# PSUM slot budget of the deferred input-norm scaling in the projection stage: how many raw accumulators wait for the row scale, and which pool holds the sum-of-squares tile

A Trainium2 kernel in Tile, reviewed for correctness before it was run.

## The reference

~~~python
import math
import jax, jax.numpy as jnp
from jax import lax
import numpy as np
D_MODEL = 1024
BATCH = 1
SEQ = 1024
DEPTH = 2
N_MEM = 256
D_MIX = D_MODEL
GROUP_WIDTH = D_MIX // 4
HEAD_DIM = 64
N_HEADS = GROUP_WIDTH // HEAD_DIM
RET_QK_DIM = HEAD_DIM // 2
RET_CHUNK = 128
RW_DECAY_LORA = 64
RW_A_LORA = 64
RW_GATE_LORA = 128
RW_DECAY_SCALE = math.exp(-0.5)
RW_GN_EPS = 64e-5
SSM_STATE = 128
SSM_GROUPS = 2
SSM_CONV = 4
SSM_CHUNK = 128
SSM_XBC = GROUP_WIDTH + 2 * SSM_GROUPS * SSM_STATE
DSA_KV_DIM = HEAD_DIM
IDX_HEADS = 4
IDX_DIM = 32
DSA_TOPK_MAX = 256
DSA_QBLOCK = 128
X_HEADS = 4
X_HEAD_DIM = D_MODEL // X_HEADS
D_FF = 2816
FFN_CONV = 3
ROPE_THETA = 10000.0
NORM_EPS = 1e-6
RET_SPLITS = (N_HEADS * RET_QK_DIM, N_HEADS * RET_QK_DIM, GROUP_WIDTH, GROUP_WIDTH)
RW_SPLITS = (GROUP_WIDTH, GROUP_WIDTH, GROUP_WIDTH, RW_DECAY_LORA, RW_A_LORA, RW_GATE_LORA)
SSM_SPLITS = (GROUP_WIDTH, SSM_XBC, N_HEADS)
DSA_SPLITS = (GROUP_WIDTH, DSA_KV_DIM, DSA_KV_DIM, IDX_HEADS * IDX_DIM, IDX_DIM, IDX_HEADS)
GROUP_COLS = (sum(RET_SPLITS), sum(RW_SPLITS), sum(SSM_SPLITS), sum(DSA_SPLITS))
N_IN = sum(GROUP_COLS)
kernel_name = "hybrid_headgroup_ret_rwkv7_ssd_dsa_block"
def split_cols(t, sizes):
    idx = [int(i) for i in np.cumsum(sizes)[:-1]]
    return jnp.split(t, idx, axis=-1)
def rms_norm(x, g, eps=NORM_EPS):
    xf = x.astype(jnp.float32)
    y = xf * lax.rsqrt(jnp.mean(xf * xf, axis=-1, keepdims=True) + eps)
    return (y * g.astype(jnp.float32)).astype(x.dtype)
def head_rms(y, eps=NORM_EPS):
    yf = y.astype(jnp.float32)
    return (yf * lax.rsqrt(jnp.mean(yf * yf, axis=-1, keepdims=True) + eps)).astype(y.dtype)
def head_layer_norm(y, eps):
    yf = y.astype(jnp.float32)
    mu = jnp.mean(yf, axis=-1, keepdims=True)
    var = jnp.mean(jnp.square(yf - mu), axis=-1, keepdims=True)
    return ((yf - mu) * lax.rsqrt(var + eps)).astype(y.dtype)
def rope(x, pos):
    half = x.shape[-1] // 2
    inv = ROPE_THETA ** (-jnp.arange(half, dtype=jnp.float32) / half)
    ang = pos.astype(jnp.float32)[:, None] * inv[None, :]
    cos = jnp.cos(ang)[:, None, :]
    sin = jnp.sin(ang)[:, None, :]
    xf = x.astype(jnp.float32)
    x1, x2 = xf[..., :half], xf[..., half:]
    return jnp.concatenate([x1 * cos - x2 * sin, x2 * cos + x1 * sin], axis=-1).astype(x.dtype)
def causal_dwconv(x, w, b):
    width, ch = w.shape
    y = lax.conv_general_dilated(x, w[:, None, :].astype(x.dtype), window_strides=(1,),
                                 padding=[(width - 1, 0)],
                                 dimension_numbers=('NWC', 'WIO', 'NWC'),
                                 feature_group_count=ch)
    return y + b.astype(x.dtype)
def token_shift_mix(f, mu):
    prev = jnp.pad(f, ((0, 0), (1, 0), (0, 0)))[:, :-1]
    return f + (prev - f) * mu
def chunked_decay_recurrence(q, k, v, log_a, chunk):
    out_dtype = v.dtype
    b, s, h, n = q.shape
    p = v.shape[-1]
    nc = s // chunk
    qc = q.astype(jnp.float32).reshape(b, nc, chunk, h, n)
    kc = k.astype(jnp.float32).reshape(b, nc, chunk, h, n)
    vc = v.astype(jnp.float32).reshape(b, nc, chunk, h, p)
    cum = jnp.cumsum(log_a.astype(jnp.float32).reshape(b, nc, chunk, h), axis=2)
    causal = jnp.tril(jnp.ones((chunk, chunk), dtype=bool))[None, None, :, :, None]
    seg = cum[:, :, :, None, :] - cum[:, :, None, :, :]
    decay = jnp.exp(jnp.where(causal, seg, -jnp.inf))
    scores = jnp.einsum('bctHn,bcsHn->bctsH', qc, kc) * decay
    y_intra = jnp.einsum('bctsH,bcsHp->bctHp', scores, vc)
    decay_to_end = jnp.exp(cum[:, :, -1:, :] - cum)
    chunk_state = jnp.einsum('bcsHn,bcsH,bcsHp->bcHnp', kc, decay_to_end, vc)
    chunk_decay = jnp.exp(cum[:, :, -1, :])
    def step(state, inp):
        cs, cd = inp
        return state * cd[:, :, None, None] + cs, state
    init = jnp.zeros((b, h, n, p), jnp.float32)
    _, prev_states = lax.scan(step, init, (jnp.moveaxis(chunk_state, 1, 0), jnp.moveaxis(chunk_decay, 1, 0)))
    prev_states = jnp.moveaxis(prev_states, 0, 1)
    y_inter = jnp.einsum('bctHn,bcHnp,bctH->bctHp', qc, prev_states, jnp.exp(cum))
    return (y_intra + y_inter).reshape(b, s, h, p).astype(out_dtype)
def retention_group(q, k, v, g, pos):
    b, s, _ = q.shape
    q = rope(q.reshape(b, s, N_HEADS, RET_QK_DIM), pos)
    k = rope(k.reshape(b, s, N_HEADS, RET_QK_DIM), pos) * (RET_QK_DIM ** -0.5)
    v = v.reshape(b, s, N_HEADS, HEAD_DIM)
    log_gamma = jnp.log(1.0 - jnp.power(2.0, -5.0 - jnp.arange(N_HEADS, dtype=jnp.float32)))
    la = jnp.broadcast_to(log_gamma, (b, s, N_HEADS))
    o = head_rms(chunked_decay_recurrence(q, k, v, la, RET_CHUNK))
    return o.reshape(b, s, GROUP_WIDTH) * jax.nn.silu(g)
def rwkv7_scan(r, w, k, v, kk, a):
    seq = [jnp.moveaxis(t.astype(jnp.float32), 1, 0) for t in (r, w, k, v, kk, a)]
    b, _, h, n = r.shape
    def step(state, inp):
        r_t, w_t, k_t, v_t, kk_t, a_t = inp
        sa = jnp.einsum('bhvk,bhk->bhv', state, -kk_t)
        state = (state * w_t[:, :, None, :] + sa[..., None] * (kk_t * a_t)[:, :, None, :]
                 + v_t[..., None] * k_t[:, :, None, :])
        return state, jnp.einsum('bhvk,bhk->bhv', state, r_t)
    init = jnp.zeros((b, h, n, n), jnp.float32)
    _, y = lax.scan(step, init, tuple(seq))
    return jnp.moveaxis(y, 0, 1).astype(r.dtype)
def rwkv7_group(r, k, v, wl, al, gl, w0, w2, a0, a2, g2, k_k, k_a, r_k, ln_w, ln_b):
    b, s, _ = r.shape
    hd = (b, s, N_HEADS, HEAD_DIM)
    log_w = -RW_DECAY_SCALE * jax.nn.sigmoid((w0 + jnp.tanh(wl) @ w2).astype(jnp.float32))
    w = jnp.exp(log_w)
    a = jax.nn.sigmoid(a0 + al @ a2)
    g = jax.nn.sigmoid(gl) @ g2
    kk = (k * k_k).reshape(hd)
    kk = kk * lax.rsqrt(jnp.sum(kk * kk, axis=-1, keepdims=True) + 1e-12)
    k = k * (1.0 + (a - 1.0) * k_a)
    rh, kh, vh = r.reshape(hd), k.reshape(hd), v.reshape(hd)
    y = rwkv7_scan(rh, w.reshape(hd), kh, vh, kk, a.reshape(hd))
    y = head_layer_norm(y, RW_GN_EPS).reshape(b, s, GROUP_WIDTH) * ln_w + ln_b
    bonus = (jnp.sum(rh * kh * r_k, axis=-1, keepdims=True) * vh).reshape(b, s, GROUP_WIDTH)
    return (y + bonus) * g
def ssd_group(z, xbc, dt, conv_w, conv_b, dt_bias, a_log, d_skip, norm_w):
    b, s, _ = z.shape
    xbc = jax.nn.silu(causal_dwconv(xbc, conv_w, conv_b))
    xs, bm, cm = split_cols(xbc, (GROUP_WIDTH, SSM_GROUPS * SSM_STATE, SSM_GROUPS * SSM_STATE))
    xs = xs.reshape(b, s, N_HEADS, HEAD_DIM)
    rep = N_HEADS // SSM_GROUPS
    bm = jnp.repeat(bm.reshape(b, s, SSM_GROUPS, SSM_STATE), rep, axis=2)
    cm = jnp.repeat(cm.reshape(b, s, SSM_GROUPS, SSM_STATE), rep, axis=2)
    dt = jax.nn.softplus((dt + dt_bias).astype(jnp.float32))
    a = -jnp.exp(a_log.astype(jnp.float32))
    y = chunked_decay_recurrence(cm, bm, xs * dt[..., None].astype(xs.dtype), dt * a, SSM_CHUNK)
    y = y + xs * d_skip[:, None]
    y = y.reshape(b, s, GROUP_WIDTH) * jax.nn.silu(z)
    return rms_norm(y, norm_w)
def dsa_group(q, k, v, iq, ik, iw, idx_k_norm, pos):
    b, s, _ = q.shape
    q = rope(q.reshape(b, s, N_HEADS, HEAD_DIM), pos)
    k = rope(k[:, :, None, :], pos)[:, :, 0]
    iq = rope(iq.reshape(b, s, IDX_HEADS, IDX_DIM), pos)
    ik = rope(rms_norm(ik, idx_k_norm)[:, :, None, :], pos)[:, :, 0]
    iw = iw * (IDX_HEADS ** -0.5 * IDX_DIM ** -0.5)
    topk = min(DSA_TOPK_MAX, s // 4)
    nb = s // DSA_QBLOCK
    scale = HEAD_DIM ** -0.5
    def to_blocks(t):
        return jnp.moveaxis(t.reshape((b, nb, DSA_QBLOCK) + t.shape[2:]), 1, 0)
    def block(args):
        q_b, iq_b, iw_b, t_b = args
        rel = jax.nn.relu(jnp.einsum('bqhd,bsd->bqhs', iq_b, ik))
        score = jnp.einsum('bqhs,bqh->bqs', rel, iw_b).astype(jnp.float32)
        causal = pos[None, :] <= t_b[:, None]
        score = jnp.where(causal[None], score, -jnp.inf)
        _, sel = lax.top_k(score, topk)
        k_sel = jax.vmap(lambda kb, ib: kb[ib])(k, sel)
        v_sel = jax.vmap(lambda vb, ib: vb[ib])(v, sel)
        logits = jnp.einsum('bqhd,bqkd->bqhk', q_b, k_sel).astype(jnp.float32) * scale
        valid = (sel <= t_b[None, :, None])[:, :, None, :]
        logits = jnp.where(valid, logits, -jnp.inf)
        p = jax.nn.softmax(logits, axis=-1).astype(v_sel.dtype)
        return jnp.einsum('bqhk,bqkd->bqhd', p, v_sel)
    out = lax.map(block, (to_blocks(q), to_blocks(iq), to_blocks(iw), pos.reshape(nb, DSA_QBLOCK)))
    return jnp.moveaxis(out, 0, 1).reshape(b, s, GROUP_WIDTH)
def cross_attention(h, memn, wq, wk, wv, wo):
    b, s, _ = h.shape
    m = memn.shape[1]
    q = (h @ wq).reshape(b, s, X_HEADS, X_HEAD_DIM)
    k = (memn @ wk).reshape(b, m, X_HEADS, X_HEAD_DIM)
    v = (memn @ wv).reshape(b, m, X_HEADS, X_HEAD_DIM)
    logits = jnp.einsum('bshd,bmhd->bhsm', q, k).astype(jnp.float32) * (X_HEAD_DIM ** -0.5)
    p = jax.nn.softmax(logits, axis=-1).astype(v.dtype)
    o = jnp.einsum('bhsm,bmhd->bshd', p, v).reshape(b, s, D_MODEL)
    return o @ wo
def conv_glu(h, w_up, conv_w, conv_b, w_down):
    gate, val = jnp.split(h @ w_up, 2, axis=-1)
    gate = jax.nn.silu(causal_dwconv(gate, conv_w, conv_b))
    return (gate * val) @ w_down
def setup_inputs(seed: int = 0) -> dict:
    key = jax.random.key(seed)
    ks = iter(jax.random.split(key, 48))
    L = DEPTH
    f32 = jnp.float32
    def nrm(shape, scale):
        return jax.random.normal(next(ks), shape, f32) * scale
    def gain(shape):
        return 1.0 + nrm(shape, 0.05)
    dt0 = jnp.exp(jax.random.uniform(next(ks), (L, N_HEADS), f32, math.log(1e-3), math.log(1e-1)))
    return {
        "x": nrm((BATCH, SEQ, D_MODEL), 1.0),
        "mem": nrm((BATCH, N_MEM, D_MODEL), 1.0),
        "norm_mix": gain((L, D_MODEL)),
        "w_in": nrm((L, D_MODEL, N_IN), D_MODEL ** -0.5),
        "rwkv_mu": jax.random.uniform(next(ks), (L, GROUP_COLS[1]), f32, 0.0, 1.0),
        "rwkv_w0": nrm((L, GROUP_WIDTH), 1.0) - 1.0,
        "rwkv_w2": nrm((L, RW_DECAY_LORA, GROUP_WIDTH), 0.5 * RW_DECAY_LORA ** -0.5),
        "rwkv_a0": nrm((L, GROUP_WIDTH), 0.1),
        "rwkv_a2": nrm((L, RW_A_LORA, GROUP_WIDTH), RW_A_LORA ** -0.5),
        "rwkv_g2": nrm((L, RW_GATE_LORA, GROUP_WIDTH), RW_GATE_LORA ** -0.5),
        "rwkv_k_k": 0.85 + nrm((L, GROUP_WIDTH), 0.05),
        "rwkv_k_a": gain((L, GROUP_WIDTH)),
        "rwkv_r_k": nrm((L, N_HEADS, HEAD_DIM), 0.1),
        "rwkv_ln_w": gain((L, GROUP_WIDTH)),
        "rwkv_ln_b": nrm((L, GROUP_WIDTH), 0.02),
        "ssm_conv_w": nrm((L, SSM_CONV, SSM_XBC), SSM_CONV ** -0.5),
        "ssm_conv_b": nrm((L, SSM_XBC), 0.02),
        "ssm_dt_bias": dt0 + jnp.log(-jnp.expm1(-dt0)),
        "ssm_a_log": jnp.log(jax.random.uniform(next(ks), (L, N_HEADS), f32, 1.0, 16.0)),
        "ssm_d": gain((L, N_HEADS)),
        "ssm_norm": gain((L, GROUP_WIDTH)),
        "idx_k_norm": gain((L, IDX_DIM)),
        "w_out": nrm((L, D_MIX, D_MODEL), D_MIX ** -0.5),
        "norm_cross": gain((L, D_MODEL)),
        "norm_mem": gain((L, D_MODEL)),
        "wq_x": nrm((L, D_MODEL, D_MODEL), D_MODEL ** -0.5),
        "wk_x": nrm((L, D_MODEL, D_MODEL), D_MODEL ** -0.5),
        "wv_x": nrm((L, D_MODEL, D_MODEL), D_MODEL ** -0.5),
        "wo_x": nrm((L, D_MODEL, D_MODEL), D_MODEL ** -0.5),
        "norm_ffn": gain((L, D_MODEL)),
        "w_up": nrm((L, D_MODEL, 2 * D_FF), D_MODEL ** -0.5),
        "ffn_conv_w": nrm((L, FFN_CONV, D_FF), FFN_CONV ** -0.5),
        "ffn_conv_b": nrm((L, D_FF), 0.02),
        "w_down": nrm((L, D_FF, D_MODEL), D_FF ** -0.5),
        "norm_final": gain((D_MODEL,)),
    }
def reference(x, mem, norm_mix, w_in, rwkv_mu, rwkv_w0, rwkv_w2, rwkv_a0, rwkv_a2, rwkv_g2,
              rwkv_k_k, rwkv_k_a, rwkv_r_k, rwkv_ln_w, rwkv_ln_b, ssm_conv_w, ssm_conv_b,
              ssm_dt_bias, ssm_a_log, ssm_d, ssm_norm, idx_k_norm, w_out, norm_cross, norm_mem,
              wq_x, wk_x, wv_x, wo_x, norm_ffn, w_up, ffn_conv_w, ffn_conv_b, w_down, norm_final):
    s = x.shape[1]
    pos = jnp.arange(s, dtype=jnp.int32)
    h = x
    for l in range(DEPTH):
        hn = rms_norm(h, norm_mix[l])
        proj = hn @ w_in[l]
        ret_p, rw_p, ssm_p, dsa_p = split_cols(proj, GROUP_COLS)
        rq, rk, rv, rg = split_cols(ret_p, RET_SPLITS)
        o_ret = retention_group(rq, rk, rv, rg, pos)
        rw_p = token_shift_mix(rw_p, rwkv_mu[l])
        wr, wk, wv, wwl, wal, wgl = split_cols(rw_p, RW_SPLITS)
        o_rw = rwkv7_group(wr, wk, wv, wwl, wal, wgl, rwkv_w0[l], rwkv_w2[l], rwkv_a0[l], rwkv_a2[l],
                           rwkv_g2[l], rwkv_k_k[l], rwkv_k_a[l], rwkv_r_k[l], rwkv_ln_w[l], rwkv_ln_b[l])
        sz, sxbc, sdt = split_cols(ssm_p, SSM_SPLITS)
        o_ssm = ssd_group(sz, sxbc, sdt, ssm_conv_w[l], ssm_conv_b[l], ssm_dt_bias[l], ssm_a_log[l],
                          ssm_d[l], ssm_norm[l])
        dq, dk, dv, diq, dik, diw = split_cols(dsa_p, DSA_SPLITS)
        o_dsa = dsa_group(dq, dk, dv, diq, dik, diw, idx_k_norm[l], pos)
        h = h + jnp.concatenate([o_ret, o_rw, o_ssm, o_dsa], axis=-1) @ w_out[l]
        memn = rms_norm(mem, norm_mem[l])
        h = h + cross_attention(rms_norm(h, norm_cross[l]), memn, wq_x[l], wk_x[l], wv_x[l], wo_x[l])
        h = h + conv_glu(rms_norm(h, norm_ffn[l]), w_up[l], ffn_conv_w[l], ffn_conv_b[l], w_down[l])
    return rms_norm(h, norm_final)
_drawn_inputs = setup_inputs
def setup_inputs(seed=0):
    import zlib
    import numpy as np
    out = dict(_drawn_inputs(seed))
    spreads = {}
    factors = {'rwkv_w2': 2.71,
     'rwkv_a0': 3.574,
     'rwkv_k_k': 8.0,
     'rwkv_ln_w': 3.145,
     'rwkv_ln_b': 7.526,
     'ssm_conv_b': 2.911,
     'ssm_d': 3.051,
     'idx_k_norm': 6.427,
     'norm_cross': 7.576,
     'norm_mem': 5.189,
     'ffn_conv_b': 4.045}
    for name, (base, spread) in spreads.items():
        noise = np.random.default_rng([zlib.crc32(name.encode()), seed]).standard_normal(out[name].shape)
        drawn = base * np.exp(spread * noise) if base else spread * noise
        out[name] = __import__('jax').numpy.asarray(drawn.astype(out[name].dtype))
    for name, factor in factors.items():
        out[name] = (out[name] * factor).astype(out[name].dtype)
    return out
~~~

## The kernel before

This version deadlocked:

~~~text
DeadlockException: Deadlock detected!
Tile lora_14637 (needed by I-14638, InstDMACopy from kernel.py::1455) is waiting for a slot of tag 'lora' (without tag= or offset=, a tile's tag is its name) of pool 'lp' (bufs=1); all of that tag's slots are held by lora_749.
Tile act_4812 (needed by I-4816, InstActivation from kernel.py::311) is waiting for a slot of tag 'act' (without tag= or offset=, a tile's tag is its name) of pool 'actp' (bufs=6); all of that tag's slots are held by act_1772, act_1773, act_1774, act_1775, act_4808, act_4809.
Tile pacc_2273 (needed by I-2274, InstMatmult from kernel.py::213) is waiting for a slot of tag 'acc' of pool 'pa' (bufs=4); all of that tag's slots are held by pacc_1914, pacc_2065, pacc_2113, pacc_2114.
Tile whi_2415 (needed by I-2417, InstTensorCopy from kernel.py::208) is waiting for a slot of tag 'whi' (without tag= or offset=, a tile's tag is its name) of pool 'ws' (bufs=2); all of that tag's slots are held by whi_2269, whi_2381.
Tile wraw_2640 (needed by I-2641, InstDMACopy from kernel.py::223) is waiting for a slot of tag 'wraw' (without tag= or offset=, a tile's tag is its name) of pool 'wr' (bufs=3); all of that tag's slots are held by wraw_2413, wraw_2556, wraw_2598.
If the tiles on a line above must be live at the same time, raise bufs= for their tag or give some of them another tag.
  line 1546, in kernel: with tile.TileContext(nc) as tc:
~~~

Parts that the change does not touch are left out, as marked.

~~~python
import math
from contextlib import ExitStack, nullcontext
from itertools import chain
import numpy as np
import concourse.bass as bass
import concourse.tile as tile
from concourse import mybir
F32 = mybir.dt.float32
F32R = mybir.dt.float32r
BF16 = mybir.dt.bfloat16
I32 = mybir.dt.int32
AF = mybir.ActivationFunctionType
OP = mybir.AluOpType
AX = mybir.AxisListType
PSUM = bass.MemoryType.PSUM
DRAM = bass.MemoryType.DRAM
D = 1024
T = 1024
TH = 512
L = 2
NMEM = 256
FF = 2816
KC = D // 128
NF = FF // 128
EPS = 1e-6
RW_C = math.exp(-0.5)
NTOK = 328
TOPK = 256
MP = 8 * 16 * 129
GROUPS = [4, 4, 4, 5, 5]
URGENT = 3000
PACE = [(260, 0), (620, 150), (620, 150), (460, 100)]
# ... lines 33 to 59 left out
J_RW, J_DQ, J_IQ, J_KK, J_RQ, J_RK, J_RG, J_Z, J_X = 0, 8, 10, 11, 12, 13, 14, 16, 18
VEC = {}
# ... lines 62 to 70 left out
NV = _vec_layout()
# ... lines 72 to 121 left out
def prep(inp):
# ... lines 123 to 170 left out
    put("ikg", np.tile(ikg, (1, 4)), 1)
    put("ikgs", np.tile(np.concatenate([ikg[:, 16:], ikg[:, :16]], 1), (1, 4)), 1)
# ... lines 173 to 187 left out
class K:
    def __init__(self, ctx, tc, a, out, dbg=None):
        self.tc, self.nc, self.a, self.out, self.dbg = tc, tc.nc, a, out, dbg
        pool = lambda name, bufs, **kw: ctx.enter_context(tc.tile_pool(name=name, bufs=bufs, **kw))
# ... lines 192 to 199 left out
        self.pa = pool("pa", 4, space=PSUM)
        self.pt = self.pa
        self.pr = pool("pr", 2, space=PSUM)
        self.px = pool("px", 2, space=PSUM)
        self.dp = pool("dp", 1, space=DRAM)
        self.spill = {}
# ... lines 206 to 209 left out
    def lo(self, lo, src, hi, eng=None):
        (eng or self.nc.vector).tensor_tensor(out=lo, in0=src, in1=hi.bitcast(F32), op=OP.subtract)
    def mm(self, out, lhsT, rhs, start=True, stop=True):
        self.nc.tensor.matmul(out, lhsT=lhsT, rhs=rhs, start=start, stop=stop)
    def mm3(self, out, wh, wl, xh, xl, start=True, stop=True):
        self.mm(out, wh, xh, start, False)
        self.mm(out, wh, xl, False, False)
        self.mm(out, wl, xh, False, stop)
    def slab(self, src, n=1024):
        with self.urgent():
            raw = self.wr.tile([128, 1024], F32, name="wraw", tag="wraw")
# ... lines 221 to 223 left out
            hi = self.ws.tile([128, 1024], F32R, name="whi", tag="whi")
            lo = self.ws.tile([128, 1024], F32R, name="wlo", tag="wlo")
            self.hilo(hi[:, :n], lo[:, :n], raw[:, :n])
        return Slab(hi, lo)
    def dram(self, name, shape, dt=F32):
        return self.dp.tile(list(shape), dt, name=name, tag=name)
    def bc(self, ap, n):
        return ap.to_broadcast([ap.shape[0], n])
    def rsq(self, pool, src, n, scale, eps, name, bufs=None):
        r = pool.tile([128, 16], F32, name=name, tag=name, **({"bufs": bufs} if bufs else {}))
        if isinstance(eps, float):
            self.nc.vector.tensor_scalar(r[:, :n], src, scale, eps, op0=OP.mult, op1=OP.add)
        else:
            self.nc.vector.scalar_tensor_tensor(r[:, :n].rearrange("p (a b) -> p a b", b=eps.shape[-1]),
                                                src.rearrange("p (a b) -> p a b", b=eps.shape[-1]), scale,
                                                eps, op0=OP.mult, op1=OP.add)
        self.nc.gpsimd.tensor_tensor(out=r[:, :n], in0=r[:, :n], in1=self.mhalf[:, :n], op=OP.pow)
        return r
    def setup(self):
        nc, a = self.nc, self.a
        self.vec = self.cp.tile([128, L, NV], F32, name="vec")
        nc.scalar.dma_start(self.vec, a["vec"].rearrange("l p n -> p l n"))
        self.x0 = []
        for k in range(KC):
            t = self.hp.tile([128, TH], F32, name="h", tag="h")
            last = (nc.sync if k % 2 else nc.scalar).dma_start(t, a["xT"][k * 128:(k + 1) * 128, 0:TH])
            self.x0.append(t)
        self.first, self.nslab = last, 0
        self.mhalf = self.cp.tile([128, 16], F32, name="mhalf")
        nc.vector.memset(self.mhalf, -0.5)
    def setup2(self):
        nc, a = self.nc, self.a
        self.cm = self.cp.tile([128, 9, 128], F32, name="cm")
        nc.scalar.dma_start(self.cm, a["cm"])
        self.I = self.cm[:, 0, :]
        self.causal = self.cm[:, 1, :]
        self.ones = self.cm[:, 7, 6:7]
        self.hm2 = self.cm[:, 7, 4:6]
        self.Ur = self.cp.tile([128, 128], F32R, name="Ur")
        ur = self.op.tile([128, TH], F32, name="nt", tag="tmp", bufs=6)
        nc.scalar.dma_start(ur[:, :128], a["ur"])
        nc.scalar.copy(self.Ur, ur[:, :128])
        hb = self.cp.tile([128, L, 4], F32, name="hb")
        nc.vector.tensor_scalar(hb[:, :, 0:2], self.V("w0", 2), 0.5, None, op0=OP.mult)
        nc.vector.tensor_scalar(hb[:, :, 2:4], self.V("a0", 2), 0.5, None, op0=OP.mult)
        self.hb = hb
        self.hka = self.cp.tile([128, L, 2], F32, name="hka")
        self.hkb = self.cp.tile([128, L, 2], F32, name="hkb")
        nc.vector.tensor_scalar(self.hka, self.V("ka", 2), 0.5, None, op0=OP.mult)
        nc.vector.tensor_scalar(self.hkb, self.V("ka", 2), -0.5, 1.0, op0=OP.mult, op1=OP.add)
        an = self.cp.tile([128, L, 4], F32, name="an")
        nc.scalar.activation(an, self.V("alog", 4), AF.Exp)
        nc.vector.tensor_scalar(an, an, -1.0, None, op0=OP.mult)
        self.aneg = an
        self.I2 = self.cp.tile([128, 64], F32, name="I2")
        for o in (0, 64):
            nc.gpsimd.tensor_copy(self.I2[o:o + 64], self.cm[o:o + 64, 0, o:o + 64])
        self.causr = self.cp.tile([128, 128], F32R, name="causr")
        nc.scalar.copy(self.causr, self.causal)
    def V(self, name, n=1, l=None, j=0):
        at = VEC[name] + j
        if l is None:
            return self.vec[:, :, at:at + n]
        return self.vec[:, l, at:at + n]
    def sq_acc(self, acc, x, k, eng=None):
        nc = self.nc
        n = x.shape[-1]
        if k == 0:
            nc.scalar.activation(acc, x, AF.Square)
        else:
            s = self.op.tile([128, TH], F32, name="sq", tag="tmp", bufs=6)
            nc.scalar.activation(s[:, :n], x, AF.Square)
            (eng or (nc.vector if k == KC - 1 else nc.gpsimd)).tensor_tensor(out=acc, in0=acc, in1=s[:, :n], op=OP.add)
    def rstd(self, acc, n, nfeat):
        nt = n // 128
        ss = self.pt.tile([128, 512], F32, name="ss", tag="acc")
        for t in range(nt):
            self.mm(ss[:, t:t + 1], acc[:, t * 128:(t + 1) * 128], self.ones)
        return self.rsq(self.op, ss[:, :nt], nt, 1.0 / nfeat, EPS, "rsn", 3)
    def rstd_bc(self, r, n):
        bcp = self.pt.tile([128, 512], F32, name="rbc", tag="acc")
        for t in range(n // 128):
            self.mm(bcp[:, t * 128:(t + 1) * 128], self.bc(r[:, t:t + 1], 128), self.I)
        return bcp
    def gained(self, x, gname, l, k, dst=None):
        hl = dst if dst is not None else self.hn.tile([128, 2, TH], F32R, name="hn", tag="hn")
        g = self.V(gname, 1, l, k)
        self.nc.scalar.mul(hl[:, 0, :], x, g)
        self.nc.vector.scalar_tensor_tensor(hl[:, 1, :], x, g, hl[:, 0, :].bitcast(F32), op0=OP.mult, op1=OP.subtract)
        return hl
    def norm(self, xs, gname, l, r):
        n = TH
        outs = []
        with self.urgent():
            bcp = self.rstd_bc(r, n)
            for k in range(KC):
                t = self.op.tile([128, TH], F32, name="nt", tag="tmp", bufs=6)
                self.nc.vector.scalar_tensor_tensor(t[:, :n], xs[k][:, :n], self.V(gname, 1, l, k), bcp[:, :n],
                                                    op0=OP.mult, op1=OP.mult)
                hl = self.hn.tile([128, 2, TH], F32R, name="hn", tag="hn")
                self.hilo(hl[:, 0, :], hl[:, 1, :], t[:, :n], self.nc.gpsimd if k % 3 == 2 else None)
                outs.append(hl)
        return outs
    def urgent(self):
        return self.tc.high_priority(offset=URGENT)
    def load_h(self, l, hf, own=None):
        src = self.a["xT"][:, hf * TH:(hf + 1) * TH] if l == 0 else self.spill[hf]
        hs = []
        for k in range(KC):
            t = (own or self.hp).tile([128, TH], F32, name="h", tag="h", bufs=KC)
            self.nc.scalar.dma_start(t, src[k * 128:(k + 1) * 128, :])
            hs.append(t)
        return hs
    def proj(self, l, hf):
        nc = self.nc
        if l:
            hs, acc, hn = self.cur[hf]
            self.put_h(hf, hs)
        else:
            hs = self.x0 if hf == 0 else self.load_h(l, hf)
            acc = self.newacc()
            hn = []
            for k in range(KC):
                hn.append(self.gained(hs[k], "nmix", l, k))
        rb = self.op.tile([128, TH + 2], F32, name="rb", tag="gs", bufs=2)[:, :TH]
        late = []
        def evac(ps, dst):
            e = self.op.tile([128, TH], F32, name="pev", tag="tmp", bufs=6)
            nc.vector.tensor_tensor(out=e, in0=ps, in1=rb, op=OP.mult)
            nc.scalar.dma_start(dst, e)
        key = f"{l}{hf}"
        g = {n: self.dram(f"{n}{key}", [c, 128, TH]) for n, c in
             [("rw", 8), ("ds", 4), ("rt", 4), ("ss", 8)]}
        g["tk"] = self.dram(f"tk{key}", [4, 128, NTOK])
        self.G[l, hf] = g
        order = [("ds", 8, 4), "tok", ("rw", 0, 8), ("ss", 16, 8), ("rt", 12, 4)]
        for item in order:
            if item == "tok":
                self.proj_tok(l, hn, r, g["tk"])
                yield 13
                continue
            name, j0, n = item
            for j in range(n):
                w = self.slab(self.a["win"][l, j0 + j])
                ps = self.pa.tile([128, TH], F32, name="pacc", tag="acc")
                for k in range(KC):
                    self.mm3(ps, w[:, 0, k * 128:(k + 1) * 128], w[:, 1, k * 128:(k + 1) * 128],
                             hn[k][:, 0, :], hn[k][:, 1, :], k == 0, k == KC - 1)
                if name == "ds" and j < 3:
                    late.append((ps, g[name][j]))
                    if l == 0 and j == 0:
                        if hf == 0:
                            self.setup2()
                        for k in range(KC):
                            self.sq_acc(acc, hs[k], k, nc.vector)
                    with self.urgent():
                        if j == 1:
                            r = self.rstd(acc, TH, D)
                        elif j == 2:
                            nc.scalar.copy(rb, self.rstd_bc(r, TH))
                    if j == 2:
                        for x in late:
                            evac(*x)
                else:
                    evac(ps, g[name][j])
                yield 5.2
    def proj_tok(self, l, hn, r, dst):
        pss = [(self.pa if t < 2 else self.pt).tile([128, 512], F32, name="ptok", tag="acc")
               for t in range(4)]
        for k0, kn in ((0, 3), (3, 3), (6, 2)):
            w = self.slab(self.a["wtok"][l, :, k0 * NTOK:(k0 + kn) * NTOK], kn * NTOK)
            for t in range(4):
                for i in range(kn):
                    k = k0 + i
                    hi, lo = hn[k][:, 0, t * 128:(t + 1) * 128], hn[k][:, 1, t * 128:(t + 1) * 128]
                    self.mm3(pss[t][:, :NTOK], hi, lo, w[:, 0, i * NTOK:(i + 1) * NTOK],
                             w[:, 1, i * NTOK:(i + 1) * NTOK], k == 0, k == KC - 1)
        for t in range(4):
            e = self.op.tile([128, TH], F32, name="pev", tag="tmp", bufs=6)
            self.nc.scalar.mul(e[:, :NTOK], pss[t][:, :NTOK], r[:, t:t + 1])
            self.nc.scalar.dma_start(dst[t], e[:, :NTOK])
    def memkv_steps(self, l):
        nc = self.nc
        n = NMEM
        ms = [self.ap_.tile([128, 4, n], F32, name="act", tag="act") for _ in range(2)]
        src = self.a["memT"].rearrange("(k p) t -> p k t", p=128)
        for i in range(2):
            nc.scalar.dma_start(ms[i], src[:, 4 * i:4 * i + 4, :])
        ms = [ms[k // 4][:, k % 4, :] for k in range(KC)]
        mn = [self.ap_.tile([128, 2, 2, n], F32R, name="act", tag="act") for _ in range(4)]
        mn = [mn[k // 2][:, :, k % 2, :] for k in range(KC)]
        for k in range(KC):
            self.gained(ms[k], "nmem", l, k, mn[k])
        if l == 0:
            acc = self.op.tile([128, TH], F32, name="macc", tag="tmp", bufs=6)[:, :n]
            for k in range(KC):
                self.sq_acc(acc, ms[k], k)
            self.rmem = self.lp.tile([128, 16], F32, name="rmem")
            self.rbm = self.lp.tile([128, n], F32, name="rbm")
        late = []
        def evac(ps, dst):
            e = self.op.tile([128, TH], F32, name="pev", tag="tmp", bufs=6)
            nc.vector.tensor_tensor(out=e[:, :n], in0=ps[:, :n], in1=self.rbm, op=OP.mult)
            nc.scalar.dma_start(dst, e[:, :n])
        kv = self.dram(f"kv{l}", [4, 128, 1024])
        self.kv[l] = kv
        for h in range(4):
            for i in range(2):
                w = self.slab(self.a["wk"][l, 2 * h + i])
                ps = self.pa.tile([128, TH], F32, name="pacc", tag="acc")
                for k in range(KC):
                    self.mm3(ps[:, :n], w[:, 0, k * 128:(k + 1) * 128], w[:, 1, k * 128:(k + 1) * 128],
                             mn[k][:, 0, :], mn[k][:, 1, :], k == 0, k == KC - 1)
                late.append((ps, kv[h, :, i * 256:(i + 1) * 256]))
                if l == 0 and h == 0:
                    if i == 0:
                        nc.vector.tensor_copy(self.rmem[:, 0:2], self.rstd(acc, n, D)[:, 0:2])
                    else:
                        nc.scalar.copy(self.rbm, self.rstd_bc(self.rmem, n)[:, :n])
                if l or h or i:
                    while late:
                        evac(*late.pop(0))
                yield 2.6
            pss = [self.pt.tile([128, TH], F32, name="pacc", tag="acc") for m in range(2)]
# ... lines 448 to 457 left out
            for m in range(2):
                e = self.op.tile([128, TH], F32, name="pev", tag="tmp", bufs=6)
# ... lines 460 to 469 left out
    def dense(self, l, w, xs, hs, acc, norm):
        for o in range(8):
            s = self.slab(self.a[w][l, o])
            ps = self.pa.tile([128, TH], F32, name="pacc", tag="acc")
# ... lines 474 to 478 left out
    def newacc(self, own=None):
        return (own or self.op).tile([128, TH], F32, name="acc", tag="acc", bufs=2 if own else 1)
    def load_mo(self, l, hf):
        self.mo = []
        for k in range(KC):
            t = self.op.tile([128, TH], F32, name="nt", tag="tmp", bufs=6)
            last = self.nc.scalar.dma_start(t, self.MO[l, hf][k // 2][k % 2])
            hl = self.hn.tile([128, 2, TH], F32R, name="hn", tag="hn")
# ... lines 487 to 489 left out
    def outer(self, l, hf, own=None, after=()):
# ... lines 491 to 499 left out
        if own:
            rb = own.tile([128, TH], F32, name="rb")
        else:
            rb, hn = None, self.norm(hs, "nffn", l, self.rstd(acc, TH, D))
        acc2, hn2 = self.newacc(own), []
        yield from self.ffn(l, hf, hn, hs, acc2, (hn2, "nmix", l + 1) if l + 1 < L else None, acc, rb)
        self.cur[hf] = hs, acc2, hn2
    def cross(self, l, hn, acc, hs, gain):
        nc = self.nc
        rq = self.op.tile([128, 16], F32, name="rq", tag="rq", bufs=1)
        def scales():
            with self.urgent():
                r = self.rstd(acc, TH, D)
                nc.vector.tensor_scalar(rq[:, 0:4], r[:, 0:4], 1.0 / 16, None, op0=OP.mult)
                nc.vector.tensor_scalar(rq[:, 4:8], r[:, 0:4], -1.0 / 16, None, op0=OP.mult)
        def queries(h):
            qs = []
            for i in range(2):
                s = self.slab(self.a["wq"][l, 2 * h + i])
                ps = self.pa.tile([128, TH], F32, name="pacc", tag="acc")
# ... lines 520 to 522 left out
                q = self.ap_.tile([128, 2, TH], F32R, name="act", tag="act")
# ... lines 524 to 528 left out
        def weights(h, qs):
            kv = self.slab(self.kv[l][h])
            P = [self.op.tile([128, TH], F32, name="xP", tag="tmp", bufs=6) for _ in range(2)]
            P = [P[t // 2][:, (t % 2) * 256:(t % 2) * 256 + 256] for t in range(4)]
            sm = self.op.tile([128, 16], F32, name="xsm", tag="xsm", bufs=2)
            for tp in range(2):
                lg = self.pt.tile([128, 2, 256], F32, name="lg", tag="acc")
# ... lines 536 to 553 left out
        def attend(kv, P):
            PT, xo = [], []
            for m in range(2):
                ps = self.pt.tile([128, TH], F32, name="ptp", tag="acc")
                for t in range(4):
                    nc.tensor.transpose(ps[:, t * 128:(t + 1) * 128], P[t][:, m * 128:(m + 1) * 128], self.I)
                pt = self.ap_.tile([128, 2, TH], F32R, name="act", tag="act")
                with self.urgent():
                    self.hilo(pt[:, 0, :], pt[:, 1, :], ps)
                PT.append(pt)
            for d in range(2):
                ps = self.pt.tile([128, TH], F32, name="po", tag="acc")
# ... lines 566 to 569 left out
                x = self.ap_.tile([128, 2, TH], F32R, name="act", tag="act")
# ... lines 571 to 579 left out
        for hp_ in range(2):
# ... lines 581 to 592 left out
            for o in range(0, 8, 2):
                s = self.slab(self.a["wo2"][l, hp_, o // 2])
                for o2 in range(2):
                    ps = self.pa.tile([128, TH], F32, name="pacc", tag="acc")
                    for k in range(4):
                        c = (o2 * 4 + k) * 128
                        self.mm3(ps, s[:, 0, c:c + 128], s[:, 1, c:c + 128], xo[k][:, 0, :], xo[k][:, 1, :],
                                 k == 0, k == 3)
                    self.add_h(hs, o + o2, ps, acc if hp_ else None, gain and (hn2, gain, l))
                yield 5.2
        return hn2, acc
    def ffn(self, l, hf, hn, hs, acc, norm, acc0, rb):
# ... lines 605 to 610 left out
        def up(f):
            pss = []
            for i in range(2):
                s = self.slab(self.a["wup"][l, 2 * f + i])
                ps = self.pa.tile([128, TH], F32, name="pacc", tag="acc")
# ... lines 616 to 618 left out
                pss.append(ps)
                if rb is not None and f == 0:
                    with self.urgent():
                        if i == 0:
                            self.rs = self.rstd(acc0, TH, D)
                        else:
                            nc.scalar.copy(rb, self.rstd_bc(self.rs, TH))
            gs = self.op.tile([128, TH + 2], F32, name="gs", tag="gs", bufs=2)
# ... lines 627 to 636 left out
            c = self.op.tile([128, TH], F32, name="cv", tag="tmp", bufs=6)
# ... lines 638 to 643 left out
            th = self.op.tile([128, TH], F32, name="th", tag="tmp", bufs=6)
            nc.scalar.activation(th, c, AF.Tanh, scale=0.5)
            nc.vector.scalar_tensor_tensor(c, th, 1.0, c, op0=OP.add, op1=OP.mult)
            u = self.ap_.tile([128, 2, TH], F32R, name="act", tag="act")
# ... lines 648 to 653 left out
        for gi, g in enumerate(groups):
# ... lines 655 to 662 left out
            for o in range(8):
                s = self.slab(self.a["wdn"][l, o, :, g[0] * 128:(g[0] + n) * 128], n * 128)
                ps = self.pa.tile([128, TH], F32, name="pacc", tag="acc")
# ... lines 666 to 670 left out
    def finish(self, hf):
        hs, acc, _ = self.cur[hf]
        r = self.rstd(acc, TH, D)
        yield
        bcp = self.rstd_bc(r, TH)
        for k in range(KC):
            t = self.op.tile([128, TH], F32, name="nt", tag="tmp", bufs=6)
# ... lines 678 to 685 left out
    def rwkv(self, l, hf):
# ... lines 687 to 690 left out
        self.WC = self.lp.tile([128, 2, 8], F32, name="WC", tag="WC", bufs=2)
# ... lines 692 to 709 left out
    def RT(self, name, shape, dt=F32, bufs=None):
        return self.rw.tile([128] + shape, dt, name="r_" + name, tag="r_" + name, bufs=bufs)
    def rw_shift(self, dst, raw, l, hf, c0, tiles):
        nc = self.nc
        for i, j in enumerate(tiles):
            G = self.G[l, hf]["rw"][j]
# ... lines 716 to 739 left out
    def rw_pre(self, l, hf, qr, p):
# ... lines 741 to 744 left out
        ps = lambda nm: self.pr.tile([128, 2, 256], F32, name=nm, tag="pr")
# ... lines 746 to 767 left out
        nb = ps("rnb")
        ss = ps("rss").rearrange("p a b -> p (a b)")
        for t in range(2):
            self.mm(ss[:, 2 * t:2 * t + 2], sq[:, t * 128:(t + 1) * 128], self.hm2)
        rs = self.rsq(self.rw, ss[:, 0:4], 4, 1.0, 1e-12, "r_rs")
        rx = self.head_bc(self.rw, rs, 4, "r_rx")
        for t in range(2):
# ... lines 775 to 797 left out
        for e in range(2):
            am = self.pr.tile([128, 2, 128], F32, name="pab", tag="pr")
# ... lines 800 to 823 left out
    def rw_unit(self, l, u, p):
        nc, R = self.nc, self.RT
        ts, tt, stt = nc.vector.tensor_scalar, nc.vector.tensor_tensor, nc.vector.scalar_tensor_tensor
        ps = lambda nm: self.pr.tile([128, 4, 128], F32, name=nm, tag="pr")
# ... lines 828 to 832 left out
        TM, RR = R("TM", [3, 128]), R("RR", [2, 2, 64])
# ... lines 834 to 839 left out
        AM = R("AM", [2, 3, 128])
# ... lines 841 to 850 left out
        Z, GG, WW = R("Z", [2, 128]), R("GG", [2, 128]), R("WW", [2, 128])
# ... lines 852 to 866 left out
        for e in range(2):
            o = slice(64 * e, 64 * e + 64)
            self.mm(q[o, 0, :], GG[:, e, 0:64], AM[:, e, 0, :])
            self.mm(q[o, 1, :], GG[:, e, 64:128], AM[:, e, 0, :], True, False)
            self.mm(q[o, 1, :], vt[:, o], AM[:, e, 2, :], False, True)
        tt(out=Q, in0=q[:, 0, :], in1=IN[:, 1, :], op=OP.add)
        nc.scalar.copy(y, q[:, 1, :])
        F, Ps = R("F", [2, 64]), R("Ps", [2, 64])
        for c in range(2):
            ck = slice(64 * c, 64 * c + 64)
            ph = ps("ph").rearrange("p a b -> p (a b)")
            for e in range(2):
                o = slice(64 * e, 64 * e + 64)
                self.mm(ph[o, 0:64], GG[ck, e, 0:64], bt[ck, o])
                self.mm(ph[o, 64:128], bt[ck, o], GG[ck, e, 64:128], True, False)
                self.mm(ph[o, 64:128], kt[ck, o], vt[ck, o], False, True)
            wc = self.WC[:, p, 2 * u + c:2 * u + c + 1]
            tt(out=F[:, c, :], in0=ph[:, 0:64], in1=self.I2, op=OP.add)
            nc.scalar.mul(Ps[:, c, :], ph[:, 64:128], wc)
        S = self.S[l][p]
        ys = ps("ys")
        for c in range(2):
# ... lines 889 to 895 left out
            S2 = self.lp.tile([128, 64], F32, name=f"S{p}", tag=f"S{p}", bufs=3)
            stt(S2, sp[:, 0, 0:64], self.WC[:, p, 2 * u + c:2 * u + c + 1], Ps[:, c, :], op0=OP.mult, op1=OP.add)
            S = S2
# ... lines 899 to 901 left out
    def head_bc(self, pool, r, n, name):
        x = pool.tile([128, n, 64], F32, name=name, tag=name)
        self.nc.vector.tensor_copy(x, r[:, 0:n].rearrange("p (a o) -> p a o", o=1).to_broadcast([128, n, 64]))
        return x.rearrange("p a o -> p (a o)")
    def rw_out(self, l, hf, qr, p):
        nc, R = self.nc, self.RT
        ts, tt, stt = nc.vector.tensor_scalar, nc.vector.tensor_tensor, nc.vector.scalar_tensor_tensor
        ps = lambda nm: self.pr.tile([128, 512], F32, name=nm, tag="pr")
# ... lines 910 to 917 left out
        nc.scalar.activation(sq, y, AF.Square)
        ss = ps("rss")
        for t in range(2):
            self.mm(ss[:, 2 * t:2 * t + 2], sq[:, t * 128:(t + 1) * 128], self.hm2)
        rs = self.rsq(self.rw, ss[:, 0:4], 4, 1.0 / 64, 64e-5, "r_rs")
        rx = self.head_bc(self.rw, rs, 4, "r_rx")
        nb = ps("rnb")
# ... lines 925 to 931 left out
    def ssd(self, l, hf):
# ... lines 933 to 935 left out
        def R(name, shape, dt=F32, bufs=None):
            return xp.tile([128] + shape, dt, name="s_" + name, tag="s_" + name, bufs=bufs)
# ... lines 938 to 960 left out
        cdp = self.px.tile([128, 512], F32, name="cdp", tag="px")
# ... lines 962 to 964 left out
        for qr in range(2):
            BC = R("BC", [2, 4, 256], F32R)
            xs = R("xs", [2, 256])
            Gx = self.G[l, hf]["ss"]
            c0 = qr * 256
            for j in range(6):
# ... lines 971 to 973 left out
                else:
                    nc.sync.dma_start(raw[:, 3:], Gx[2 + j][:, 0:256])
                    if hf:
                        nc.sync.dma_start(raw[:, 0:3], self.G[l, 0]["ss"][2 + j][:, TH - 3:TH])
                    else:
                        nc.gpsimd.memset(raw[:, 0:3], 0.0)
# ... lines 980 to 1004 left out
            ss = self.px.tile([128, 512], F32, name="sss", tag="px")
            for t in range(2):
                for p in range(2):
                    self.mm(ss[:, t:t + 1], sq[:, p, t * 128:(t + 1) * 128], self.ones, p == 0, p == 1)
            rs = self.rsq(xp, ss[:, 0:2], 2, 1.0 / 256, EPS, "s_rs")
            nb = self.px.tile([128, 512], F32, name="snb", tag="px")
            for t in range(2):
# ... lines 1012 to 1015 left out
    def ssd_chunk(self, l, R, BC, xs, y, dt, lhl, cd, c, ci):
# ... lines 1017 to 1019 left out
        px = lambda nm: self.px.tile([128, 4, 128], F32, name=nm, tag="px")
        cau = self.causal
        lm = R("sh", [2, 4, 128], F32R)
        for i in range(2):
            for h in range(4):
                nc.scalar.mul(lm[:, i, h, :], cau, lhl[:, i, 4 * c + h:4 * c + h + 1].bitcast(F32))
        sg = px("sg")
        for i in range(2):
            self.mm(sg, self.Ur, lm[:, i], i == 0, i == 1)
        E = R("E", [4, 128])
        act(E, sg, AF.Exp)
        xt = px("xt")
        for p in range(2):
            nc.tensor.transpose(xt[:, p, :], xs[:, p, sl], self.I)
        bt = R("bt", [2, 2, 128], F32R)
        btp = px("btp")
        for i in range(2):
            for g in range(2):
# ... lines 1038 to 1046 left out
        self.hilo(vd[:, 0], vd[:, 1], v)
        cb = px("cb")
        for g in range(2):
            self.mm3(cb[:, g, :], BC[:, 0, g, sl], BC[:, 1, g, sl], BC[:, 0, 2 + g, sl], BC[:, 1, 2 + g, sl])
# ... lines 1051 to 1057 left out
        self.hilo(sh[:, 0], sh[:, 1], sc)
        ecp = px("ecp")
        lx = R("lx", [2, 4, 64], F32R)
        nc.scalar.copy(lx, lhl[:, :, 4 * c:4 * c + 4].bitcast(F32).rearrange("p i (h o) -> p i h o", o=1)
# ... lines 1062 to 1066 left out
        act(ec, ecp[:, 0:2, :], AF.Exp)
        yi = px("yi")
        for g in range(2):
            vs = lambda i: vv[:, i, 2 * g:2 * g + 2, :]
            self.mm3(yi[:, 2 * g:2 * g + 2, :], vs(0), vs(1), sh[:, 0, g], sh[:, 1, g])
        St = self.SS[l]
        if St is not None:
            yo = px("yo")
            for g in range(2):
                self.mm3(yo[:, g, :], St[1][:, 0, 2 * g:2 * g + 2, :], St[1][:, 1, 2 * g:2 * g + 2, :],
                         BC[:, 0, 2 + g, sl], BC[:, 1, 2 + g, sl])
            tt(out=ec, in0=yo[:, 0:2, :], in1=ec, op=OP.mult)
        for e in range(2):
# ... lines 1080 to 1083 left out
            else:
                nc.vector.tensor_copy(y[o, :, sl], src)
        sp = px("ssp")
        for g in range(2):
            self.mm3(sp[:, g, :], bt[:, 0, g], bt[:, 1, g], vd[:, 0, 2 * g:2 * g + 2, :], vd[:, 1, 2 * g:2 * g + 2, :])
        S2 = self.lp.tile([128, 4, 64], F32, name="SSf", tag="SSf", bufs=2)
# ... lines 1090 to 1096 left out
        Sr = self.lp.tile([128, 2, 4, 64], F32R, name="SSr", tag="SSr", bufs=1)
        self.hilo(Sr[:, 0], Sr[:, 1], S2)
        self.SS[l] = (S2, Sr)
    def ret(self, l, hf):
# ... lines 1101 to 1103 left out
        def R(name, shape, dt=F32, bufs=None):
            return xp.tile([128] + shape, dt, name="e_" + name, tag="e_" + name, bufs=bufs)
        Gr, Gt = self.G[l, hf]["rt"], self.G[l, hf]["tk"]
        for qr in range(2):
# ... lines 1108 to 1140 left out
            ss = self.px.tile([128, 512], F32, name="ess", tag="px")
            for t in range(2):
                for p in range(2):
                    self.mm(ss[:, 4 * t + 2 * p:4 * t + 2 * p + 2], th[:, p, t * 128:(t + 1) * 128], self.hm2)
            rs = self.rsq(xp, ss[:, 0:8], 8, 1.0 / 64, self.cm[:, 7, 8:12].rearrange("p (o h) -> p o h", o=1)
                          .to_broadcast([128, 2, 4]), "e_rs")
            nb = self.px.tile([128, 2, 256], F32, name="enb", tag="px")
# ... lines 1148 to 1154 left out
    def ret_chunk(self, l, R, qm, kh, z, gt, ci):
# ... lines 1156 to 1158 left out
        px = lambda nm: self.px.tile([128, 4, 128], F32, name=nm, tag="px")
# ... lines 1160 to 1162 left out
        self.hilo(vv[:, 0], vv[:, 1], v)
        sp = px("esc")
        self.mm3(sp, kh[:, 0, sl], kh[:, 1, sl], qm[:, 0, :, sl], qm[:, 1, :, sl])
        sc = R("sc", [4, 128])
# ... lines 1167 to 1169 left out
        kt = R("kt", [2, 128], F32R)
        ktp = px("ktp")
        for i in range(2):
            nc.tensor.transpose(ktp[:, i, :], kh[:, i, sl].bitcast(F32), self.I)
        nc.scalar.copy(kt, ktp[:, 0:2, :])
        St = self.RS[l]
        zp = px("ezp")
        for p in range(2):
            o, pp = zp[:, 2 * p:2 * p + 2, :], slice(p * 128, p * 128 + 128)
            self.mm3(o, vv[:, 0, pp], vv[:, 1, pp], sh[:, 0, 2 * p:2 * p + 2, :], sh[:, 1, 2 * p:2 * p + 2, :],
                     True, St is None)
            if St is not None:
                self.mm3(o, St[1][:, 0, pp], St[1][:, 1, pp], qm[:, 0, 2 * p:2 * p + 2, sl],
                         qm[:, 1, 2 * p:2 * p + 2, sl], False, True)
        for e in range(2):
            o = slice(64 * e, 64 * e + 64)
            nc.scalar.copy(z[o, :, sl], zp.rearrange("p (g e) t -> p g e t", g=2)[o, :, e, :])
        dp = px("edp")
        d = dp.rearrange("p a b -> p (a b)")[:, 0:256]
        self.mm3(d, kt[:, 0], kt[:, 1], vv[:, 0], vv[:, 1])
        S2 = self.lp.tile([128, 256], F32, name="RSf", tag="RSf", bufs=2)
# ... lines 1191 to 1195 left out
        Sr = self.lp.tile([128, 2, 256], F32R, name="RSr", tag="RSr", bufs=1)
# ... lines 1197 to 1203 left out
    def dsa(self, l, hf):
# ... lines 1205 to 1207 left out
        def R(name, shape, dt=F32, bufs=None):
            return xp.tile([128] + shape, dt, name="d_" + name, tag="d_" + name, bufs=bufs)
        G, Gt = self.G[l, hf]["ds"], self.G[l, hf]["tk"]
        tcs = slice(hf * TH, hf * TH + TH)
        NS = (hf + 1) * TH
# ... lines 1213 to 1217 left out
        def temps():
            P = R("P", [2, T])
# ... lines 1220 to 1234 left out
        IK = R("IK", [T], F32R)
# ... lines 1236 to 1239 left out
        ss = self.px.tile([128, 512], F32, name="dss", tag="px")
        for t in range(4):
            self.mm(ss[:, t:t + 1], sq[:, t * 128:(t + 1) * 128], self.cm[:, 7, 12:13])
        rs = self.rsq(xp, ss[:, 0:4], 4, 1.0 / 32, EPS, "d_rs")
        nb = self.px.tile([128, 512], F32, name="dnb", tag="px")
        for t in range(4):
# ... lines 1246 to 1262 left out
        qd = self.dram(f"iqd{l}{hf}", [2, 128, TH])
        q2 = R("pt", [2, 2, 256], F32R).rearrange("p a b c -> p a (b c)")
        self.hilo(q2[:, 0], q2[:, 1], x)
        nc.sync.dma_start(qd.rearrange("a p t -> p a t"), q2.bitcast(F32))
# ... lines 1267 to 1271 left out
        for i in range(2):
            q2 = R("pt", [2, 2, 256], F32R).rearrange("p a b c -> p a (b c)")
            o = sq
            a, b = (x, w) if i == 0 else (w, x)
# ... lines 1276 to 1284 left out
        SC = {}
# ... lines 1286 to 1293 left out
        for B in big:
            n, t0 = (B + 1) * 128, (B % 4) * 128
            IQ = R("Q", [2, 4, 128], F32R)[:, 0]
# ... lines 1297 to 1301 left out
            for s0 in range(0, n, 512):
                m = min(512, n - s0)
                for h in range(4):
                    ps = self.px.tile([128, 512], F32, name="isc", tag="px")
# ... lines 1306 to 1322 left out
        VV = R("VV", [2, 8, 64], F32R)
# ... lines 1324 to 1336 left out
    def dsa_select(self, R, SC, big):
# ... lines 1338 to 1345 left out
        P = R("P", [2, T])
# ... lines 1347 to 1394 left out
        for i in range(nb):
            B = big[i]
# ... lines 1397 to 1404 left out
    def dsa_attend(self, l, hf, R, B, bias, K1, VV, qq):
# ... lines 1406 to 1408 left out
        Q = R("Q", [2, 4, 128], F32R)
# ... lines 1410 to 1414 left out
        for p in range(2):
            P = R("P", [2, T])
            mx = R("mx", [2, 4])
            for e in range(2):
                h = 2 * p + e
                prev = -3.4e38
                for ci, s0 in enumerate(range(0, n, 512)):
                    m = min(512, n - s0)
                    lg = self.px.tile([128, 512], F32, name="dlg", tag="px")
# ... lines 1424 to 1434 left out
            ov = self.px.tile([128, 512], F32, name="dov", tag="px")
            for s0 in range(0, B + 1, 2):
                k = min(2, B + 1 - s0)
                tp = self.px.tile([128, 2, 2, 128], F32, name="dtp", tag="px")
                for j in range(k):
                    for e in range(2):
                        nc.tensor.transpose(tp[:, j, e, :], P[:, e, (s0 + j) * 128:(s0 + j + 1) * 128], self.I)
                pt = R("pt", [2, 2, 256], F32R)
                self.hilo(pt[:, 0, :k], pt[:, 1, :k], tp[:, :k].rearrange("p j e t -> p j (e t)"))
                for j in range(k):
                    s = s0 + j
                    self.mm3(ov[0:64, 0:256], VV[:, 0, s, :], VV[:, 1, s, :], pt[:, 0, j], pt[:, 1, j],
                             s == 0, s == B)
            ob = R("ob", [256])
# ... lines 1449 to 1451 left out
    def layer_consts(self, l):
        nc = self.nc
        self.lo_w = self.lp.tile([128, 512], F32, name="lora", tag="lora", bufs=1)
        nc.scalar.dma_start(self.lo_w, self.a["lora"][l])
        self.w2, self.g2 = self.lo_w[:, 0:256], self.lo_w[:, 256:512]
    def mixers(self, l, hf, which=("rw", "dsa", "ssd", "ret")):
        if hf == 0:
            self.layer_consts(l)
            self.S[l], self.SS[l], self.RS[l] = {}, None, None
            for p in range(2):
                self.S[l][p] = self.lp.tile([128, 64], F32, name=f"S{p}", tag=f"S{p}", bufs=3)
# ... lines 1463 to 1474 left out
    def pool(self, name, bufs, side):
        return self.tc.tile_pool(name=name, bufs=bufs, side=side, reuse_waits="tile")
    def run(self):
# ... lines 1478 to 1480 left out
        self.carry = self.lp.tile([128, NF, 2], F32, name="carry")
        self.schedule()
    def paced(self, main, total, wait, side):
        done, side = 0.0, [[g, t, 0.0] for g, t in side]
        for w in main:
            done += w
            part = (done - wait) / (total - wait)
            for j in side:
                while j[0] and j[2] < part * j[1]:
                    w2 = next(j[0], None)
                    if w2 is None:
                        j[0] = None
                    else:
                        j[2] += w2
        for j in side:
            if j[0]:
                for _ in j[0]:
# ... lines 1498 to 1507 left out
    def clear_xd(self):
# ... lines 1509 to 1511 left out
        zz = self.op.tile([128, TH], F32, name="nt", tag="tmp", bufs=6)
# ... lines 1513 to 1517 left out
    def schedule(self):
        P, O = self.proj, self.outer
# ... lines 1520 to 1529 left out
        self.paced(O(1, 0), *PACE[3], self.mixers(1, 1))
        with self.pool("late", 1, "left") as self.own:
            for _ in O(1, 1, self.own, self.finish(0)):
                pass
# ... lines 1534 to 1538 left out
def kernel(**inputs):
    import concourse.bacc as _bacc
    from concourse.bass_utils import run_bass_kernel_spmd as _run
    arrays = prep(inputs)
    nc = _bacc.Bacc("TRN2", target_bir_lowering=False, num_devices=1)
    aps = {n: nc.dram_tensor(f"in_{n}_dram", v.shape, F32, kind="ExternalInput").ap() for n, v in arrays.items()}
    out = nc.dram_tensor("out_0_dram", (D, T), F32, kind="ExternalOutput").ap()
# ... lines 1546 to 1550 left out
~~~

## The change

The projection starts its matmuls on gained but unnormalised activations and applies the reciprocal RMS at evacuation, so the first accumulators must wait in PSUM for the scale. The change shortens that wait: every projection except the very first holds two accumulators instead of three, computing the statistic after the first tile and broadcasting it after the second. The first projection still defers three, and puts its statistic tile in pool `px`, leaving the four `acc` slots to the three accumulators and the broadcast.

~~~diff
--- before.py
+++ after.py
@@ -293,11 +293,12 @@
         else:
             s = self.op.tile([128, TH], F32, name="sq", tag="tmp", bufs=6)
             nc.scalar.activation(s[:, :n], x, AF.Square)
             (eng or (nc.vector if k == KC - 1 else nc.gpsimd)).tensor_tensor(out=acc, in0=acc, in1=s[:, :n], op=OP.add)
-    def rstd(self, acc, n, nfeat):
+    def rstd(self, acc, n, nfeat, side=False):
         nt = n // 128
-        ss = self.pt.tile([128, 512], F32, name="ss", tag="acc")
+        ss = (self.px.tile([128, 512], F32, name="ss", tag="px") if side
+              else self.pt.tile([128, 512], F32, name="ss", tag="acc"))
         for t in range(nt):
             self.mm(ss[:, t:t + 1], acc[:, t * 128:(t + 1) * 128], self.ones)
         return self.rsq(self.op, ss[:, :nt], nt, 1.0 / nfeat, EPS, "rsn", 3)
     def rstd_bc(self, r, n):
@@ -345,9 +346,9 @@
             hn = []
             for k in range(KC):
                 hn.append(self.gained(hs[k], "nmix", l, k))
         rb = self.op.tile([128, TH + 2], F32, name="rb", tag="gs", bufs=2)[:, :TH]
-        late = []
+        late, behind = [], 1 if l or hf else 2
         def evac(ps, dst):
             e = self.op.tile([128, TH], F32, name="pev", tag="tmp", bufs=6)
             nc.vector.tensor_tensor(out=e, in0=ps, in1=rb, op=OP.mult)
             nc.scalar.dma_start(dst, e)
@@ -368,21 +369,21 @@
                 ps = self.pa.tile([128, TH], F32, name="pacc", tag="acc")
                 for k in range(KC):
                     self.mm3(ps, w[:, 0, k * 128:(k + 1) * 128], w[:, 1, k * 128:(k + 1) * 128],
                              hn[k][:, 0, :], hn[k][:, 1, :], k == 0, k == KC - 1)
-                if name == "ds" and j < 3:
+                if name == "ds" and j <= behind:
                     late.append((ps, g[name][j]))
                     if l == 0 and j == 0:
                         if hf == 0:
                             self.setup2()
                         for k in range(KC):
                             self.sq_acc(acc, hs[k], k, nc.vector)
                     with self.urgent():
-                        if j == 1:
-                            r = self.rstd(acc, TH, D)
-                        elif j == 2:
+                        if j == behind - 1:
+                            r = self.rstd(acc, TH, D, behind > 1)
+                        elif j == behind:
                             nc.scalar.copy(rb, self.rstd_bc(r, TH))
-                    if j == 2:
+                    if j == behind:
                         for x in late:
                             evac(*x)
                 else:
                     evac(ps, g[name][j])
~~~

## The check

The check is the build for the chip, then a run in the instruction-level simulator with its race detector on. The run must end, and the outputs must be finite and agree with the reference within bounds. The ways it can end:

A. it passes
B. a data race: two accesses to the same memory (SBUF, PSUM or DRAM) that nothing orders, a PSUM bank conflict among them
C. a semaphore race: a wait that different increments can meet, or an increment or clear that is not ordered with a wait and can change what the wait sees
D. deadlock or hang: instructions wait on each other for ever, whether the build finds the cycle, the simulator stops, or the run times out
E. NaN or inf turns up in an output or on the way
F. wrong values: finite, but they differ from the reference by more than the check allows
G. a read of memory that was never written or still holds another tile's data, or an access out of bounds
H. the build refuses the kernel: no space, an operand or instruction that the hardware rules do not allow, or a check of the builder such as low-precision accumulation
I. the chip stops the program with an error

## The review, before the run

**The old cycle.** The report names `pacc_1914`, `pacc_2065`, `pacc_2113` and `pacc_2114` as holders of `acc`. The adjacent pair 2113/2114 fits the two V accumulators `pss` of `memkv_steps(0)`. 1914 and 2065 fit tiles j=0 and j=1 of `proj(0,1)`, which sat in `late` until j=2. `pacc_2273` is then j=2: three deferred tiles plus two V tiles exceed `pool("pa", 4)`. `whi_2269` (j=2) and `whi_2381` (j=3) hold both `ws` slots, so later slabs stall too.

**New order for `proj(0,1)`.** `behind = 1`. At j=0 come ps0, the squares, then `r = self.rstd(...)` in `acc`; at j=1 come ps1, `rstd_bc`, the copy into `rb`, and both evacuations. No yield separates ps1 from its evacuation.

The instruction numbers imply this interleaving: memkv K i=0, P j=0, K i=1, P j=1, V opens, P j=2, and so on. The yields are unchanged, so that order should hold. Counting `acc` slots:
- After K i=0 and P j=0: psA and ps0 are held; both `ss` tiles are transient.
- K i=1: psA, ps0, psB and `rbc` make 4. `rbm` needs only that `rbc`, then psA and psB leave.
- P j=1: ps0, ps1 and `rbc` make 3, then all leave.
- V open: pss0, pss1 and at most one or two of ps2/ps3, which evacuate directly because `rb` exists.

**Tag order in `tmp`.** The old late `pev` tiles also stood ahead of the V evacuation. Now the j=1 `pev` tiles depend only on `rb`, and the K `pev` tiles before them only on `rbm`. No backward edge is left.

**`proj_tok`.** It needs four `acc` slots, and an open `pss` pair across it would lock `ws`. `wraw_2556`, `2598` and `2640` are spaced 42 apart, which matches the token slabs (36 matmuls plus 6). Either reading of slab 2413 puts the second V slab before them.

**`proj(0,0)`.** `behind = 2`: ps0, ps1, ps2 and `rbc` make exactly 4, with `ss` in `px`. The mixers that use `px` start later (`lora_749` lies beyond the ds and token items), and `ss` is freed after the first operation of `rsq`. Banks: 4 + 2 + 2 = 8 of 2 KiB, the full PSUM that the Trainium skill's "PSUM — Partial Sum Buffer" page gives; no pool grew.

**Layer 1.** `acc` comes from `self.cur[hf]` and is complete before j=0. Slots are ps0, a transient `ss`, ps1 and `rbc`, lighter than before.

**Definitions and values.** `r` is set at j=0 or j=1, before "tok" reads it. With `l == 0`, the squares are issued in the j=0 body, before `rstd`. `self.ones` and `self.I` come from `setup2()` during hf=0, j=0. `rb` is written before every evacuation, j=2 included. All four ds tiles are still stored once, and the arithmetic is unchanged.

**Other resources.** `rsn` (3 buffers): one `r` per projection until tok, plus the memory `r`, which is copied to `rmem`. `gs` (2 buffers): at most two `rb` tiles. `op` "acc" (1 buffer) is now released earlier. The lora and `act` lines in the report are downstream: layer 1 waiting for layer 0.

**Races.** Tile derives every wait; no manual semaphore, view or aliasing is added. The `px` tile is a whole bank like its neighbours.

**Least trusted place.** The hidden schedule: how `memkv_steps(1)` and `outer` share the same four `acc` and six `act` slots. The old report could only show the first blockage, so a second one in cross attention or the FFN is not excluded. The visible counts there stay at four or below: `up` holds two, plus one `ss` or `rbc`.

A 0.75, B 0.02, C 0.01, D 0.14, E 0.01, F 0.03, G 0.01, H 0.02, I 0.01.

Forecast: A

## The result

The version passed the check.

## Why

**The old failure.** In code order the five `acc` tiles on the report's line are 1914, 2065, the adjacent pair 2113 and 2114, then 2273. The last waits for a slot that the first four hold.

Two spacings can be counted. `act_4808`, `act_4809`, two DMAs, four tiles from `act_4812`, then I-4816 is the opening of `memkv_steps`: two `ms`, two loads, four `mn`, the first `gained`. So `act_1772` to `act_1775` are the `mn` tiles of an earlier, unfinished call, and the `act` line is downstream. `wraw_2556`, `wraw_2598` and `wraw_2640` stand 42 apart: six instructions and tiles for a slab plus 36 token matmuls. The blockage therefore lies ahead of a `proj_tok`.

The reading that fits is this. 1914 and 2065 are the first two deferred tiles of `proj(0,1)`, 2113 and 2114 are the V pair, and 2273 is the third deferred tile. Under that reading 2273 waits for a slot. The first two wait for `rb`, which comes after 2273. The V pair's `pev` tiles are later in tag `tmp` than the deferred ones. Nothing can move.

**Why the new order moves.** With `late, behind = [], 1 if l or hf else 2`, the trip j=1 computes its tile, copies `rstd_bc` into `rb` and runs `for x in late` with no yield in between. Only one raw tile of a projection with `behind` equal to 1 crosses a yield. With one memory accumulator open, the peak is four: ps0, that accumulator, and then either ps1 with `rbc` or the second memory accumulator with its own `rbc`. When the V pair opens after j=1, the projection's tiles leave directly.

**`proj(0,0)`.** It still defers three, so the three tiles and `rbc` fill `pool("pa", 4)` exactly. The statistic goes to `px`. Because tiles of one tag are first written in code order, the third accumulator no longer queues behind a tile that waits for the squares.

**Values.** `r` is bound at j = `behind` - 1, before "tok" uses it. `rb` is written before any `evac`. In the l=0 case the squares are issued in the j=0 body, ahead of `rstd`. Each `ds` tile is stored once.

**Slips that would break it.**
- `1 if l else 2` would make `proj(0,1)` defer three again, the pattern that matches the deadlock.
- Flushing at j == 2 while deferring only j <= 1 would never store the first two tiles, and the mixers would read unwritten DRAM.
- A V pair opened between j=0 and j=1, or at a yield put between ps1 and `rstd_bc`, and evacuated in code order after the flush, would ask for five slots: two V, ps0, ps1 and `rbc`. The V evacuation would again stand behind the deferred ones in `tmp`.

**Not settled.** Lines 1520 to 1529 are left out, and the gaps between the numbers are larger than the visible projection and memory code accounts for, so the trip names above are a fit. Whether shortening the deferral alone, or the `px` move alone, would have passed was not run.

## On a chip

Nothing shown ran on a chip. The change adds no hand-written synchronisation, and the several `start=True` matmuls into one bank in `rstd` and `rstd_bc` write separate columns that never accumulate, which the Trainium skill's "PSUM — Partial Sum Buffer" allows because a first matmul clears status bits and not data. Speed and the accuracy of the split F32R products on hardware remain open.

## The review in hindsight

The forecast was right. The step that decided it was "No yield separates ps1 from its evacuation", joined to the remark on "Tag order in `tmp`": together they explain both why the three-deep deferral stuck and why the two-deep one does not stick in the same way under the order that was counted.

One flaw is real. The review counts slots for a single interleaving and says "The instruction numbers imply this interleaving", yet it does not work out the neighbouring order. A V pair opened between j=0 and j=1 and evacuated after the flush would need five slots and would close the cycle again. What speaks against that order is that 2065 precedes 2113, and that rests on the fit of 2065 to j=1.

"Either reading of slab 2413 puts the second V slab before them" is likewise asserted without a count. What can be counted there is that `whi_2381` to `whi_2415` is 34: one slab, one accumulator tile, 24 matmuls and a direct evacuation.

## What to carry to other kernels

When results wait in PSUM for a factor computed later, count the raw tiles that are live when the factor's tile is asked for, both those that crossed a yield and the one just computed, add the tile that delivers the factor, then add what any interleaved generator may hold in the same tag. Check the evacuation tag too: its tiles are first written in code order, so a finished accumulator can be stuck behind an unfinished one. A count that ends exactly at the slot number may fail for another interleaving than the one it was made for, so count the neighbouring orders as well.
